# A change to a kernel

A Trainium2 kernel in raw Bass. Each change is traced through the code before it is run; then its result is given, and at the end why.

## The inputs

From the reference program:

~~~python
D_MODEL = 1024
BATCH = 1
SEQ = 512
DEPTH = 2
N_MIXERS = 3
POOL_WINDOWS = (2, 4, 8, 16)
POOL_GROUPS = len(POOL_WINDOWS)
POOL_GROUP_DIM = D_MODEL // POOL_GROUPS
SGU_CHUNK = 128
SGU_WIDTH = D_MODEL
SGU_HEAD_DIM = 128
SGU_HEADS = SGU_WIDTH // SGU_HEAD_DIM
MLA_HEADS = 16
MLA_Q_LORA = 256
MLA_KV_LORA = 128
MLA_NOPE = 128
MLA_ROPE = 64
MLA_V = 128
ROPE_THETA = 10000.0
Q_BLOCK = 128
D_FF = 4 * D_MODEL
RMS_EPS = 1e-6
LN_EPS = 1e-5
MAX_POS_OFFSET = 4096
N_POOL_LAYERS = len(range(0, DEPTH, N_MIXERS))
N_SGU_LAYERS = len(range(1, DEPTH, N_MIXERS))
N_MLA_LAYERS = len(range(2, DEPTH, N_MIXERS))
DEPTH_2 = 1
HEAD_DIM = 64
D_ATTN = D_MODEL // 2
D_RWKV = D_MODEL - D_ATTN
N_Q_HEADS = D_ATTN // HEAD_DIM
N_KV_HEADS = max(1, N_Q_HEADS // 4)
Q_PER_KV = N_Q_HEADS // N_KV_HEADS
D_KV = N_KV_HEADS * HEAD_DIM
WINDOW = 128
BLOCK = 128
N_BUCKETS = 32
MAX_DISTANCE = 128
N_RWKV_HEADS = D_RWKV // HEAD_DIM
LORA_DECAY = 64
LORA_ICLR = 64
LORA_GATE = 128
def setup_inputs(seed=0):
    out = dict(first_inputs(seed))
    for name, value in second_inputs(seed + 1).items():
        if name != "x":
            out[name + "_2"] = value
    return out
def setup_inputs(seed=0):
    import zlib
    import numpy as np
    out = dict(_drawn_inputs(seed))
    spreads = {}
    factors = {'sgu_ln_g': 2.818,
     'sgu_ln_b': 8.0,
     'norm_mix_post_2': 3.461,
     'norm_ffn_pre_2': 3.413,
     'norm_ffn_post_2': 4.987,
     'sinks_2': 8.0,
     'ln_x_g_2': 4.145,
     'ln_x_b_2': 4.465,
     'conv_b_2': 3.446}
    for name, (base, spread) in spreads.items():
        noise = np.random.default_rng([zlib.crc32(name.encode()), seed]).standard_normal(out[name].shape)
        drawn = base * np.exp(spread * noise) if base else spread * noise
        out[name] = __import__('jax').numpy.asarray(drawn.astype(out[name].dtype))
    for name, factor in factors.items():
        out[name] = (out[name] * factor).astype(out[name].dtype)
    return out
~~~

## The kernel

This version passes the check below. Parts that the changes do not touch are left out, as marked.

~~~python
import math
from contextlib import ExitStack
import numpy as np
import concourse.bass as bass
from concourse import mybir
F32 = mybir.dt.float32
FR = mybir.dt.float32r
ACT = mybir.ActivationFunctionType
ALU = mybir.AluOpType
AX = mybir.AxisListType.X
PE, ACTE, DVE, SP = (mybir.EngineType.PE, mybir.EngineType.Activation, mybir.EngineType.DVE,
                     mybir.EngineType.SP)
P = 128
D = 1024
DT = D // P
T = 512
DFF = 4096
POOL_WINDOWS = (2, 4, 8, 16)
RMS_EPS = 1e-6
LN_EPS = 1e-5
GN_EPS = 64e-5
EXP_M_HALF = math.exp(-0.5)
MASKED = -1e30
VECS = [("c", 8), ("ada_b", 96), ("norm_mix_g", 16), ("norm_mlp_g", 16), ("pool_scale", 8),
# ... lines 25 to 28 left out
VEC_AT = {}
# ... lines 30 to 34 left out
CONSTS = [("ident", 128), ("head_ones", 128), ("reverse", 128), ("tril_T", 128), ("level0", 128),
          ("levels_T", 6 * 128), ("pair_masks", 256), ("chunk_start", 512), ("pool_inv", 64)]
CONST_AT = {}
_at = 0
# ... lines 39 to 41 left out
CONST_COLS = _at
def constants():
# ... lines 44 to 46 left out
    def put(name, a, k=0):
        out[:, CONST_AT[name] + k:CONST_AT[name] + k + a.shape[1]] = a
# ... lines 49 to 53 left out
    def lower(b):
        return (row // (2 * b) == col // (2 * b)) & (row % (2 * b) >= b) & (col % (2 * b) < b)
    put("level0", lower(1))
    for n in range(6):
        put("levels_T", lower(2 ** n).T, n * P)
    put("pair_masks", same & (row < col))
    put("pair_masks", same & (row <= col), P)
    put("chunk_start", np.broadcast_to(np.arange(T) % 64 != 0, (P, T)))
    t = np.arange(16)
    for g, w in enumerate(POOL_WINDOWS):
        put("pool_inv", np.broadcast_to((1.0 / np.minimum(t + 1.0, w)).astype(np.float32), (P, 16)), 16 * g)
    table = np.zeros((33, 384), np.float32)
    for i in range(383):
# ... lines 67 to 75 left out
class Counter:
    def __init__(self, nc, name):
        self.sem = nc.alloc_semaphore(name)
        self.n = 0
        self.loop = None
    def after(self, ins, by=1):
        ins.then_inc(self.sem, by)
        self.n += by
        return (self, self.n, self.loop)
class Loop:
    def __init__(self, nc, turns, per, engines):
        self.nc, self.turns, self.per, self.engines = nc, turns, per, engines
    def __enter__(self):
        self.base = {c: c.n for c in self.per}
        for c in self.per:
            c.loop = self
        self.fori = self.nc.Fori(0, self.turns, engines=self.engines)
        self.i = self.fori.__enter__()
        return self
    def __exit__(self, *e):
        self.fori.__exit__(*e)
        if e[0]:
            return
        for c, per in self.per.items():
            assert c.n == self.base[c] + per, (c.sem, c.n - self.base[c], per)
            c.n = self.base[c] + per * self.turns
            c.loop = None
def wait(eng, *marks):
    for counter, n, loop in marks:
        if loop is not None and counter.loop is loop:
            eng.wait_ge(counter.sem, loop.i * loop.per[counter] + n)
        elif loop is not None:
            eng.wait_ge(counter.sem, n + loop.per[counter] * (loop.turns - 1))
        else:
            eng.wait_ge(counter.sem, n)
def before(mark):
    counter, n, loop = mark
    return (counter, n - loop.per[counter], loop)
def program(nc, t, out, stop=None):
    pe, act, dve, pool = (Counter(nc, n) for n in ("pe_done", "act_done", "dve_done", "pool_done"))
    hi_made, lo_made, slab_used = (Counter(nc, n) for n in ("hi_made", "lo_made", "slab_used"))
    landed = [nc.alloc_semaphore(f"slab_landed{i}") for i in range(2)]
    te, se, ve, ge, sy = nc.tensor, nc.scalar, nc.vector, nc.gpsimd, nc.sync
    te.sem_inc(slab_used.sem, 1)
    slab_used.n = 1
    def sb(name, shape, dt=F32):
        return nc.sbuf_tensor(name, shape, dt)
    def alloc(name, shape, dt=F32):
        return nc.alloc_sbuf_tensor(name, shape, dt)
# ... lines 125 to 140 left out
    bank = nc.alloc_psum_tensor("bank", [P, 8, 512], F32)
    def cst(name, k=0, n=None):
        a = CONST_AT[name] + k
        return const[:, a:a + (n or dict(CONSTS)[name])]
    def col(name, k):
        return vec[:, VEC_AT[name] + k:VEC_AT[name] + k + 1]
    ident = cst("ident")
    slabs = {"sent": 0, "split": 0, "used": 0}
    limit = {None: 999, "pool": 0, "mlp0": 33, "sgu": 45, "block1": 77, "attn": 87, "scan": 87, "mix": 87,
             "mixer": 91}[stop]
    def send(src, index=None, base=None):
# ... lines 152 to 158 left out
        else:
            sy.wait_ge(hi_made.sem, index * 2 + (s - 1))
            sy.wait_ge(lo_made.sem, index * 2 + (s - 1))
        parts = src if isinstance(src, list) else [(slice(0, 512), src)]
        if len(parts) == 1:
            a = parts[0][1]
            parts = [(0, 2, slice(0, 512), a[:, 0:2]), (2, 4, slice(0, 512), a[:, 2:4])]
        else:
            parts = [(0, 4, c, a) for c, a in parts]
# ... lines 168 to 170 left out
    def rows(w, k, cols):
        return w[512 * k:512 * k + 512, cols].rearrange("(k p) n -> p k n", p=P)
    def send_linear(w, kslabs, groups, k0=0):
        for g in groups:
            for k in range(kslabs):
                send(rows(w, k0 + k, slice(512 * g, 512 * g + 512)))
    def send_loop(turns, source):
        s0 = slabs["sent"]
# ... lines 179 to 203 left out
    TOTAL_SLABS = 2 * 32 + 8 + 4 + 10 + 4 + 32 + 16
    def slab_products(moving, banks, free, ready, first, last, weights_stationary=True):
        s = slabs["used"]
        slot = s % 2
# ... lines 208 to 215 left out
        for n, k in order:
            tile = slice(P * n, P * n + P)
            if first and k == 0:
                wait(te, *free[n])
# ... lines 220 to 227 left out
            for j, (a, b) in enumerate(three):
                mm = te.matmul(bank[:, banks[n]], a, b, start=first and k == 0 and j == 0,
                               stop=last and k == 3 and j == 2)
            if last and k == 3 and n < 3:
                full.append(pe.after(mm))
        full.append(slab_used.after(mm))
        slabs["used"] += 1
        return full
    def step(*args, **kw):
        if slabs["split"] < TOTAL_SLABS:
            split_next()
        return slab_products(*args, **kw)
    def slab_loop(turns, per):
        per = {**per, hi_made: 2, lo_made: 2, slab_used: 2}
        return Loop(nc, turns, per, [PE, ACTE, DVE])
    def end_loop(turns):
        for k in ("split", "used"):
            slabs[k] += 2 * (turns - 1)
    PROJ_GROUPS = (4, 2, 3, 1, 0)
    def all_slabs():
# ... lines 248 to 258 left out
        for half in range(2):
            w = t["w_ffn_up_2"]
            send_loop(8, lambda k, i: [
                (slice(256 * v, 256 * v + 256),
                 w[512 * k:512 * k + 512, bass.ds(i * 256 + (2048 * half + DFF * v), 256)]
                 .rearrange("(k p) n -> p k n", p=P)) for v in range(2)])
            send_linear(t["w_ffn_down_2"], 4, range(2), k0=4 * half)
        assert stop or slabs["sent"] == TOTAL_SLABS
    def act_(*a, **k):
        return act.after(se.activation(*a, **k))
    def tt(o, a, b, op):
        return dve.after(ve.tensor_tensor(o, a, b, op))
    def ts(o, a, s1, s2, op0, op1=None):
        return dve.after(ve.tensor_scalar(o, a, s1, s2, op0, op1) if op1 else ve.tensor_scalar(o, a, s1, None, op0))
    def stt(o, a, s, b, op0, op1):
        return dve.after(ve.scalar_tensor_tensor(out=o, in0=a, scalar=s, in1=b, op0=op0, op1=op1))
    rstd_bank = bank[:, 5]
    norm = {"read": []}
    class Rms:
        def __init__(self, src, sq, free=()):
            self.src, self.sq, self.k, self.marks = src, sq, 0, []
            wait(se, *free)
            wait(te, *free)
        def add(self, *ready):
            k = self.k
            wait(se, *ready)
            if k >= 4:
                wait(se, self.marks[k - 4])
            square = act_(self.sq[:, k % 4], self.src[:, k], ACT.Square)
            wait(te, square)
            for j in range(4):
                mm = te.matmul(bank[:, 4, j:j + 1], self.sq[:, k % 4, P * j:P * j + P], mean_ones[:, 0:1],
                               start=k == 0 and j == 0, stop=k == DT - 1, skip_group_check=True)
            self.marks.append(pe.after(mm))
            self.k += 1
        def end(self):
            wait(se, self.marks[-1])
            root = act_(rstd_rows[:, :], bank[:, 4, 0:4], ACT.Sqrt, bias=eps[:, 0:1])
            wait(ve, root)
            inv = dve.after(ve.reciprocal(rstd_rows[:, :], rstd_rows[:, :]))
            wait(ve, inv)
            diag = tt(rstd_diag[:, :, :], ident.unsqueeze(1).broadcast_to([P, 4, P]),
                      rstd_rows[:, :].unsqueeze(2).broadcast_to([P, 4, P]), ALU.mult)
            wait(te, diag, *norm["read"])
            return pe.after(te.matmul(rstd_bank, ones[:, :], rstd_diag[:, :, :].rearrange("p j t -> p (j t)"),
                                      start=True, stop=True))
# ... lines 305 to 309 left out
        def scale(k):
            if k >= 2:
                wait(ve, *done[k - 2])
            return stt(tmp[:, k % 2], src[:, k], g(k), rstd_bank, ALU.mult, ALU.mult)
# ... lines 314 to 331 left out
    def split_into(hi, lo, src, ready):
        wait(se, *ready)
        made = act_(hi, src, ACT.Copy)
        wait(ve, made, *ready)
        return (made, tt(lo, src, hi.bitcast(F32), ALU.subtract))
    def dump(ap, marks):
        s = nc.alloc_semaphore("dumped")
        wait(se, *marks)
        n = P * ap.shape[1] * ap.shape[2]
        se.dma_start(out.rearrange("a t f -> (a t f)")[0:n].rearrange("(p k t) -> p k t", p=P, k=ap.shape[1]), ap).then_inc(s, 16)
        se.wait_ge(s, 16)
    nobody = ()
    def modv(layer, part, k):
        a = 54 * layer + 8 * part + k
        return mod[:, a:a + 1]
    ident_in, const_in, x_in, vec_in, pool_w_in = (nc.alloc_semaphore(n) for n in ("ident_in", "const_in", "x_in", "vec_in", "pool_w_in"))
    ADA_RING = 3
    ada_landed = [nc.alloc_semaphore(f"ada_landed{i}") for i in range(ADA_RING)]
    with sb("x_rows", [P, 4, D]) as x_rows, sb("vec_rows", [P, 4, P]) as vec_rows, \
# ... lines 351 to 358 left out
        rel_in, table_out = (nc.alloc_semaphore(n) for n in ("rel_in", "table_out"))
# ... lines 360 to 362 left out
        ge.dma_start(buckets, t["buckets"]).then_inc(rel_in, 16)
        ge.dma_start(sink[:, :], t["sinks_2"].broadcast_to([P, 8])).then_inc(rel_in, 16)
        ge.dma_start(pool_w[:, :, :, :].rearrange("p g k n -> p (g k) n"),
                     t["pool_w"][0].rearrange("g (k p) n -> p (g k) n", p=P)).then_inc(pool_w_in, 16)
# ... lines 367 to 404 left out
        def ada_arrives(eng, g):
            eng.wait_ge(ada_landed[g % ADA_RING], 16 * (g // ADA_RING + 1))
# ... lines 407 to 418 left out
            def sum_on_pe(n=len(acc_used) - 1):
                wait(te, m)
                for c in range(4):
                    mm = te.matmul(bank[:, 6, 4 * g + c:4 * g + c + 1], a[:, P * c:P * c + P], ones[:, 0:1],
                                   start=True, stop=True)
                acc_used[n] = pe.after(mm)
                return acc_used[n]
# ... lines 426 to 443 left out
        def ada_row_turned(g):
            wait(te, row_copied[g])
            for c in range(4):
                mm = te.matmul(bank[:, 7, 4 * g + c:4 * g + c + 1], ada_row[0:1, row_at[g], P * c:P * c + P],
                               ones[0:1, 0:1], start=True, stop=True)
            rows_turned.append(pe.after(mm))
            return rows_turned[-1]
        def mod_columns(a, b, source, mark):
            wait(ve, mark, vec_ready)
            m = tt(mod[:, a:b], bank[:, source, a:b], vec[:, VEC_AT["ada_b"] + a:VEC_AT["ada_b"] + b], ALU.add)
            wait(ve, m)
            return m
        def gains(at, scale_at, norm_at):
            m = stt(gain[:, at:at + 8], mod[:, scale_at:scale_at + 8], 1.0, vec[:, norm_at:norm_at + 8], ALU.add, ALU.mult)
            wait(ve, m)
            return m
# ... lines 460 to 492 left out
        for g, window in enumerate(POOL_WINDOWS):
# ... lines 494 to 497 left out
            while w < window:
                if w > 1:
                    wait(ve, last)
                last = tt(sums[:, a, :, 16:], source[:, :, 16:], source[:, :, 16 - w:16 + T - w], ALU.add)
                source = sums[:, a]
                a, w = 1 - a, 2 * w
            wait(ve, last)
            mean = stt(pooled[:, 2 * g:2 * g + 2], source[:, :, 16:], 1.0 / window, hg, ALU.mult, ALU.subtract)
            inv_count = cst("pool_inv", 16 * g, 16).unsqueeze(1).broadcast_to([P, 2, 16])
            wait(ve, made[7])
            last = tt(tmp[:, :, 0:16], source[:, :, 16:32], inv_count, ALU.mult)
            wait(ve, mean, last)
            pooled_ready.append(tt(pooled[:, 2 * g:2 * g + 2, 0:16], tmp[:, :, 0:16], hg[:, :, 0:16], ALU.subtract))
        sum11 = ada_on_dve(11)
# ... lines 512 to 541 left out
        marks = []
# ... lines 543 to 558 left out
    def quarters(hi, lo, n):
        return [(hi[:, 4 * k:4 * k + 4], lo[:, 4 * k:4 * k + 4]) for k in range(n)]
    class AdaSecond:
        def __init__(self, ring, acc):
            self.ring, self.acc = ring, acc
            self.landed = [nc.alloc_semaphore(f"ada1_landed{i}") for i in range(2)]
            self.added = Counter(nc, "ada1_added")
            self.summed = Counter(nc, "ada1_summed")
            ve.sem_inc(self.added.sem, 2)
            self.added.n = 2
            self.cleared = dve.after(ve.memset(acc[:, :], 0.0))
            wait(te, self.cleared)
            self.per = {dve: 29, self.added: 4, self.summed: 1}
            self.half = 0
        def load(self, loop, units):
            turn = loop.i + 4 * self.half
            for u in units:
                if u < 2:
                    self.start = self.added.n if u == 0 else self.start
                wait(se, (self.added, self.start + u - 1, loop))
                se.dma_start(self.ring[:, u % 2], t["ada_w"][1, :, bass.ds(turn * 768 + 192 * u, 192)]
                             .rearrange("(k p) n -> p k n", p=P)).then_inc(self.landed[u % 2], 16)
        def add(self, loop, units):
            turn = loop.i + 4 * self.half
            for u in units:
                ve.wait_ge(self.landed[u % 2], turn * 32 + 16 * (u // 2 + 1))
                part = self.acc[:, 192 * u:192 * u + 192]
                m = ts(part, self.ring[:, u % 2, 0], c_act[:, 0:1], None, ALU.mult)
                for k in range(1, 8):
                    wait(ve, m)
                    ins = ve.scalar_tensor_tensor(out=part, in0=self.ring[:, u % 2, k], scalar=c_act[:, k:k + 1],
                                                  in1=part, op0=ALU.mult, op1=ALU.add)
                    m = (dve if k < 7 else self.added).after(ins)
        def columns(self, offset):
            for c in range(6):
                mm = te.matmul(bank[:, 7, c:c + 1], self.acc[:, P * c:P * c + P], ones[:, 0:1], start=True, stop=True)
            summed = self.summed.after(mm)
            wait(ve, summed)
            b = VEC_AT["ada_b"]
            if isinstance(offset, int):
                return tt(mod[:, 48 + offset:54 + offset], bank[:, 7, 0:6], vec[:, b + 42 + offset:b + 48 + offset], ALU.add)
            return tt(mod[:, bass.ds(offset + 48, 6)], bank[:, 7, 0:6], vec[:, bass.ds(offset + (b + 42), 6)], ALU.add)
        def sum_before(self, loop):
            wait(te, (self.added, self.added.n, loop), (dve, dve.n + 1 - loop.per[dve], loop))
            self.columns(loop.i * 6 + 24 * self.half)
        def finish(self):
            wait(te, (self.added, self.added.n, None), (dve, dve.n, None))
            return self.columns(48)
    def mlp(layer, norm_x, h_hi, h_lo, u_hi, u_lo, sq, free, extra=None):
# ... lines 608 to 610 left out
        for half in range(2):
            more = extra.per if extra else {}
            own = {pe: 3, act: 8, dve: 8}
            with slab_loop(4, {**own, **{c: n + own.get(c, 0) for c, n in more.items()}}) as loop:
                relus = [(act, act.n + 2 * n + 1 - 8, loop) for n in range(4)]
                if extra:
# ... lines 617 to 646 left out
            def add_to_x(o, n):
                return stt(xT[:, o], bank[:, n], modv(layer, 5, o), xT[:, o], ALU.mult, ALU.add)
# ... lines 649 to 670 left out
    with sb("u", [P, DT, T]) as u, sb("v", [P, 4, D]) as v, sb("sq_c", [P, 4, T]) as sq, \
# ... lines 672 to 674 left out
        ws_in = nc.alloc_semaphore("ws_in")
# ... lines 676 to 691 left out
        wait(ve, turned)
        masked = tt(wsT[:, :, :], bank[:, 4:6].rearrange("p b (h t) -> p (b h) t", h=4),
                    cst("tril_T").unsqueeze(1).broadcast_to([P, DT, P]), ALU.mult)
        for q in range(2):
            mm = te.matmul(bank[:, 6 + q], ones[0:1, :], bs_row[0:1, 512 * q:512 * q + 512], start=True, stop=True)
        spread = pe.after(mm)
        wait(se, spread)
        bs_ready = act_(bs[:, :], bank[:, 6:8].rearrange("p b n -> p (b n)"), ACT.Copy)
        wait(te, masked, bs_ready)
        for q in range(2):
            mm = te.matmul(bank[:, 6 + q], ones[:, :], wsT[:, 4 * q:4 * q + 4].rearrange("p h t -> p (h t)"),
# ... lines 703 to 705 left out
        for hh in range(DT):
            part = slice(P * hh, P * hh + P)
            qs_ready = stt(bs[:, part], bank[:, 6 + hh // 4, P * (hh % 4):P * (hh % 4) + P],
                           col("sgu_ln_b", hh), bs[:, part], ALU.mult, ALU.add)
        v_ready = []
        for n in range(4):
# ... lines 712 to 721 left out
        for n in range(4):
            v_ready.append(ts(v[:, n], v[:, n], mv[:, n, 0:1], mv[:, n, 1:2], ALU.subtract, ALU.mult))
        wait(te, masked)
        wait(ve, qs_ready, *u_ready)
        gated, mix_free = [], [(), ()]
        for hh in range(DT):
# ... lines 728 to 736 left out
            mixed = stt(tmp[:, hh % 2].rearrange("p (n t) -> p n t", n=4), bank[:, b].rearrange("p (n t) -> p n t", n=4),
                        col("sgu_ln_g", hh),
                        bs[:, P * hh:P * hh + P].unsqueeze(1).broadcast_to([P, 4, P]), ALU.mult, ALU.add)
            mix_free[hh % 2] = (mixed,)
            wait(ve, mixed)
# ... lines 742 to 767 left out
    def ms(name, shape, dt=F32):
        return mixer.enter_context(nc.sbuf_tensor(name, shape, dt, side="right"))
# ... lines 770 to 773 left out
    attnT = ms("attnT", [P, 4, T])
    bT = ms("bT", [P, 4, T])
    gT = ms("gT", [P, 4, T])
    bonus = ms("bonus", [P, 4, T])
# ... lines 778 to 780 left out
    cum = z_stack.enter_context(nc.sbuf_tensor("cum", [P, 4, T], F32, side="right"))
    inv_rows = z_stack.enter_context(nc.sbuf_tensor("inv_rows", [P, 4, 4, 2], F32, side="right"))
    zT = z_stack.enter_context(nc.sbuf_tensor("zT", [P, 2, T], F32, side="right"))
    qT = q_stack.enter_context(nc.sbuf_tensor("qT", [P, 4, T], F32, side="right"))
    kT = q_stack.enter_context(nc.sbuf_tensor("kT", [P, T], F32, side="right"))
    vT = q_stack.enter_context(nc.sbuf_tensor("vT", [P, T], F32, side="right"))
# ... lines 787 to 797 left out
    lora_in = nc.alloc_semaphore("lora_in")
    bias_in = nc.alloc_semaphore("bias_in")
# ... lines 800 to 810 left out
    R = {}
    def after_z():
        wait(se, *proj[18:20])
        R["z"] = (act_(zT[0:64, 0], zT[0:64, 0], ACT.Tanh), act_(zT[:, 1], zT[:, 1], ACT.Sigmoid))
    def turn_bias():
        te.wait_ge(bias_in, 16)
        wait(te, *proj)
        for q in range(4):
            mm = te.matmul(bank[:, q], cst("reverse"), bias_rev[:, 2 * q:2 * q + 2].rearrange("p h j -> p (h j)"),
                           start=True, stop=True)
        m = pe.after(mm)
        wait(ve, m)
        R["bias"] = dve.after(ve.tensor_copy(bias[:, :, :].rearrange("p (b h) j -> p b (h j)", b=4), bank[:, 0:4]))
    def loras():
# ... lines 825 to 836 left out
        for i in range(4):
            R["cum"] = dve.after(ve.tensor_tensor_scan(cum[:, i], cst("chunk_start"), cum[:, i], 0.0, ALU.mult, ALU.add))
    def rates():
        wait(te, R["d"])
        for i in range(4):
            mm = te.matmul(bank[:, 4 + i], lora[64:128, 0, P * i:P * i + P], zT[64:128, 0], start=True, stop=True)
        m = pe.after(mm)
        wait(se, m)
        for i in range(4):
            R["a"] = act_(aT[:, i], bank[:, 4 + i], ACT.Sigmoid, bias=col("a0_2", i))
    kk = ar[:, :, 0]
    def norms():
# ... lines 849 to 854 left out
        for j in range(4):
            for i in range(4):
                a = 8 * j + 2 * i
                mm = te.matmul(bank[:, 4, a:a + 2], sc[:, i, P * j:P * j + P], cst("head_ones")[:, 0:P:64],
                               start=True, stop=True)
        m = pe.after(mm)
# ... lines 861 to 868 left out
        m = dve.after(ve.tensor_copy(spread_inv.rearrange("p j i (h d) -> p (j i h) d", h=2),
                                     rows2.unsqueeze(2).broadcast_to([P, 32, 64])))
        R["spread"] = m
        R["root"] = root
    def norms_back():
        wait(te, R["spread"])
        for i in range(4):
            for j in range(4):
                mm = te.matmul(bank[:, 4 + i, P * j:P * j + P], spread_inv[:, j, i], ident, start=True, stop=True)
        m = pe.after(mm)
        wait(ve, m)
        R["kk"] = tt(kk, kk, bank[:, 4:8], ALU.mult)
    def keys():
        wait(ve, R["a"], R["root"])
        for i in range(4):
            m1 = ts(sc[:, i], aT[:, i], col("k_a_2", i), one_less[:, 14 + i:15 + i], ALU.mult, ALU.add)
        wait(ve, m1)
        R["k"] = tt(kkT[:, :, :], kkT[:, :, :], sc[:, :, :], ALU.mult)
        wait(ve, R["kk"])
        R["b"] = tt(bT[:, :, :], kk, aT[:, :, :], ALU.mult)
    def bonuses():
        wait(ve, R["k"], *proj[6:10])
        for i in range(4):
            m3 = stt(sc[:, i], rT[:, i], col("r_k_2", i), kkT[:, i], ALU.mult, ALU.mult)
        R["m3"] = m3
        wait(te, m3, R["kk"])
        for i in range(4):
            mm = te.matmul(bank[:, 4 + i], cst("head_ones"), sc[:, i], start=True, stop=True)
        m = pe.after(mm)
        wait(ve, m, *proj[14:18])
        R["bonus"] = tt(bonus[:, :, :], bank[:, 4:8], vvT[:, :, :], ALU.mult)
    kk4, cum4 = (a.rearrange("p i (c s) -> p i c s", s=64) for a in (kk, cum[:, :, :]))
    def exponentials():
        wait(se, R["b"], R["k"])
        R["e3"] = act_(aT[:, :, :], cum[:, :, :], ACT.Exp, scale=-1.0)
        wait(se, R["e3"])
        R["e1"] = act_(cum[:, :, :], cum[:, :, :], ACT.Exp)
    def with_decay():
        wait(ge, R["e3"])
        R["B"] = pool.after(ge.tensor_tensor(bT[:, :, :], bT[:, :, :], aT[:, :, :], ALU.mult))
        wait(ge, R["m3"])
        R["K"] = pool.after(ge.tensor_tensor(kkT[:, :, :], kkT[:, :, :], aT[:, :, :], ALU.mult))
        wait(ge, R["e1"])
        for i in range(4):
            R["A"] = pool.after(ge.tensor_tensor(kk4[:, i, :, 1:], kk4[:, i, :, 1:], cum4[:, i, :, 0:63], ALU.mult))
        R["R"] = pool.after(ge.tensor_tensor(rT, rT, cum[:, :, :], ALU.mult))
        R["pc"] = pool.after(ge.tensor_copy(pc[:, :, :], cum4[:, :, :, 63]))
    def gates():
        wait(te, R["bonus"])
        for i in range(4):
            mm = te.matmul(bank[:, 4 + i], lora[:, 1, P * i:P * i + P], zT[:, 1], start=True, stop=True)
        m = pe.after(mm)
        wait(se, m, R["K"])
        R["g"] = act_(gT[:, :, :], bank[:, 4:8], ACT.Copy)
    def evacuate(o, n):
        if o < 6:
            return act_(dest[o], bank[:, n], ACT.Copy, scale=0.125 if o < 4 else 1.0)
        here = act_(dest[o], bank[:, n], ACT.Copy, scale=one_less[:, o - 6:o - 5])
        wait(ve, here)
        return stt(dest[o][:, 1:], bank[:, n, 0:T - 1], col("rwkv_shift_mix_2", o - 6),
                   dest[o][:, 1:], ALU.mult, ALU.add)
    beside = {(1, 1): [loras], (2, 0): [rates], (3, 0): [norms], (3, 1): [norms_back],
              (4, 0): [keys], (4, 1): [exponentials, bonuses, with_decay]}
    for place, g in enumerate(PROJ_GROUPS):
        for k, m in enumerate(quarters(h_hi, h_lo, 2)):
            full = step(m, range(4), free, ready[4 * k:4 * k + 4] if place == 0 else None, k == 0, k == 1)
            for f in beside.get((place, k), ()):
                f()
        for n in range(4):
# ... lines 938 to 960 left out
    M = [{} for _ in range(8)]
    def read(it, what):
        return (M[it][what],) if it >= 0 else ()
    score_bank = (0, 6)
    def score(it):
        n, half = divmod(it, 2)
        j0 = 128 if n == 0 else 0
        r0 = 64 * half
        wait(te, *read(it - 2, "biased"))
        for i in range(4):
            mm = te.matmul(bank[:, score_bank[half] + i // 2, 256 * (i % 2) + j0:256 * (i % 2) + 256],
                           qT[r0:r0 + 64, i, P * n:P * n + P],
                           kT[r0:r0 + 64, P * n - P + j0:P * n + P], start=True, stop=True)
        M[it]["scored"] = pe.after(mm)
# ... lines 975 to 996 left out
    def take(it):
        n, half = divmod(it, 2)
        r0 = 64 * half
        wait(se, M[it]["summed"])
        M[it]["got"] = act_(attnT[r0:r0 + 64, :, P * n:P * n + P],
                            bank[r0:r0 + 64, 4 + half].rearrange("p (i t) -> p i t", i=4), ACT.Copy)
    def softmax_end(it):
# ... lines 1004 to 1012 left out
        wait(ve, rec)
        probs = tt(s, s, sm[:, 3].unsqueeze(2).broadcast_to([P, 4, 256 - j0]), ALU.mult)
        wait(te, probs, v_ready, *read(it - 1, "copied"))
        for q in range(j0 // 128, 2):
# ... lines 1017 to 1040 left out
    softmax.close()
    if stop == "attn":
        return dump(attnT[:, :, :], attn_ready)
    q_stack.close()
    z_stack.close()
    bonus_ready, g_ready = R["bonus"], R["g"]
    ready = [*attn_ready, M[7]["copied"], M[7]["turned"], R["A"], R["B"], R["K"], R["R"], R["pc"], bonus_ready, g_ready]
    o_rows = ms("o_rows", [P, 4, 8, 64])
    with sb("kend", [P, 2, 4, P]) as kend, sb("rows", [P, 3, 4, P]) as rows_, sb("m_b", [P, 8, 2, P]) as m_b, \
            sb("m_k", [P, 8, 2, P]) as m_k, sb("xx", [P, 8, 2, P]) as xx, sb("ct", [P, 8, P]) as ct, \
            sb("t1", [P, 8, P]) as t1, sb("zneg", [P, 512]) as zneg, sb("vz", [P, 2, 4, P]) as vz, \
            sb("state", [P, 4, P]) as state, sb("scaled", [P, 4, P]) as scaled:
        for e in (te, ve, se, ge):
            wait(e, *ready)
        zero = dve.after(ve.memset(state[:, :, :], 0.0))
        state_ready = [zero]
        halves = [slice(0, 64), slice(64, 128)]
        w = tmp[:, :].rearrange("p h (i d) -> p h i d", i=4)
        clear_w = dve.after(ve.memset(w, 0.0))
        clear = dve.after(ve.memset(vz[:, :, :, :], 0.0))
        wait(se, clear_w, clear)
        def padded(o, src, scale=1.0):
            for hp in range(2):
                cc = slice(64 * hp, 64 * hp + 64)
                m = act_(o[:, hp, :, cc], src[:, :, cc], ACT.Copy, scale=scale)
            return m
        last = {"w": [], "o": [], "z": [], "all": []}
        k_rows, b_rows, v_rows = rows_[:, 0], rows_[:, 1], rows_[:, 2]
        heads = [(4 * hp + i, slice(64 * hp, 64 * hp + 64), i) for hp in range(2) for i in range(4)]
        masks = cst("pair_masks").unsqueeze(1).broadcast_to([P, 2, 256])
        def per_head(a):
            return a.unsqueeze(1).broadcast_to([P, 4, P])
        def pair_products(stationary, first_bank, hp, tok):
            for g, rr, i in heads[4 * hp:4 * hp + 4]:
                mm = te.matmul(bank[:, first_bank + i // 2, 256 * (i % 2):256 * (i % 2) + 256],
                               stationary[rr, i, tok], ar[rr, i, :, tok], start=True, stop=True)
            return pe.after(mm)
        def masked_pairs(out_, first_bank, hp):
            for b in range(2):
                m = tt(out_[:, 4 * hp + 2 * b:4 * hp + 2 * b + 2].rearrange("p g a t -> p g (a t)"),
                       bank[:, first_bank + b].rearrange("p (g c) -> p g c", g=2), masks, ALU.mult)
            return m
        for j in range(4):
            tok = slice(P * j, P * j + P)
            mb, mn, pairs = [None] * 2, [None] * 2, [None] * 2
            x_ready_ = [None, None]
            wait(te, *last["w"])
            pairs[0] = pair_products(bT, 6, 0, tok)
            wait(te, *last["o"])
            pairs[1] = pair_products(bT, 4, 1, tok)
            wait(te, *last["z"], *state_ready)
            for hp in range(2):
                for g, rr, i in heads[4 * hp:4 * hp + 4]:
                    mm = te.matmul(bank[:, 2 * hp, P * i:P * i + P], ar[rr, i, 0, tok], bT[rr, i, tok], start=True, stop=True)
                mn[hp] = pe.after(mm)
            wait(ve, *last["all"])
            for hp in range(2):
                g4 = slice(4 * hp, 4 * hp + 4)
                wait(ve, pairs[hp])
                mb[hp] = masked_pairs(m_b, 6 - 2 * hp, hp)
                wait(ve, mn[hp], mb[hp])
                a1 = tt(xx[:, g4, 0], bank[:, 2 * hp].rearrange("p (g t) -> p g t", g=4), per_head(cst("level0")), ALU.mult)
                a2 = tt(xx[:, g4, 1], m_b[:, g4, 0], per_head(cst("levels_T", 0, P)), ALU.mult)
                wait(ve, a1, a2)
                x_ready_[hp] = tt(xx[:, g4], ident.unsqueeze(1).unsqueeze(1).broadcast_to([P, 4, 2, P]), xx[:, g4], ALU.subtract)
            wait(te, *last["all"])
            for q, src in enumerate((kkT, bT)):
                kend_ready = tt(kend[:, q].rearrange("p i (c s) -> p i c s", c=2),
                                src[:, :, tok].rearrange("p i (c s) -> p i c s", c=2),
                                pc[:, :, 2 * j:2 * j + 2].unsqueeze(3).broadcast_to([P, 4, 2, 64]), ALU.mult)
            marks = {"mk": [], "rows": []}
            def beside_level(level):
                if level in (1, 2):
                    hp = level - 1
                    wait(te, *marks["mk"])
                    made = pair_products(kkT, 6, hp, tok)
                    wait(ve, made)
                    marks["mk"] = [masked_pairs(m_k, 6, hp)]
                elif level == 3:
                    wait(te, kend_ready, *marks["mk"])
                    for q in range(2):
                        for i in range(4):
                            mm = te.transpose(bank[:, 6 + q, P * i:P * i + P], kend[:, q, i], ident)
                    turned = pe.after(mm)
                    wait(se, turned)
                    marks["rows"] = [act_(rows_[:, 0:2].rearrange("p q i d -> p q (i d)"), bank[:, 6:8], ACT.Copy)]
                elif level == 4:
                    wait(te, *marks["rows"])
                    for i in range(4):
                        mm = te.transpose(bank[:, 6, P * i:P * i + P], vvT[:, i, tok], ident)
                    turned = pe.after(mm)
                    wait(se, turned)
                    marks["rows"].append(act_(rows_[:, 2].rearrange("p i d -> p (i d)"), bank[:, 6], ACT.Copy))
                    marks["rows"].append(padded(vz, bank[:, 6].rearrange("p (i d) -> p i d", i=4)))
            t_done, y_done = [(), ()], [(), ()]
            for level in range(1, 6):
                t_ready = [None, None]
                for hp in range(2):
                    g4 = slice(4 * hp, 4 * hp + 4)
                    wait(ge, mb[hp], *t_done[hp])
                    c_ready = pool.after(ge.tensor_tensor(ct[:, g4], m_b[:, g4, 0], per_head(cst("levels_T", P * level, P)), ALU.mult))
                    wait(te, c_ready, x_ready_[hp])
                    for i in range(4):
                        g = 4 * hp + i
                        mm = te.matmul(bank[:, hp, P * i:P * i + P], ct[:, g], xx[:, g, 0], start=True, stop=True)
                    t_done[hp] = (pe.after(mm),)
                    wait(se, *t_done[hp], *y_done[hp])
                    t_ready[hp] = act_(t1[:, g4].rearrange("p g t -> p (g t)"), bank[:, hp], ACT.Copy)
                for hp in range(2):
                    g4 = slice(4 * hp, 4 * hp + 4)
                    wait(te, t_ready[hp])
                    for i in range(4):
                        g, b = 4 * hp + i, 2 + 2 * hp + i // 2
                        if level < 5:
                            te.matmul(bank[:, b, 256 * (i % 2):256 * (i % 2) + P], xx[:, g, 1], t1[:, g], start=True, stop=True)
                        mm = te.matmul(bank[:, b, 256 * (i % 2) + P:256 * (i % 2) + 256], t1[:, g], xx[:, g, 1], start=True, stop=True)
                    y_done[hp] = (pe.after(mm),)
                    wait(ve, *y_done[hp])
                    y = bank[:, 2 + 2 * hp:4 + 2 * hp].rearrange("p b (g a t) -> p (b g) a t", g=2, a=2)
                    if level < 5:
                        x_ready_[hp] = tt(xx[:, g4], xx[:, g4], y, ALU.subtract)
                    else:
                        x_ready_[hp] = tt(xx[:, g4, 1], xx[:, g4, 1], y[:, :, 1], ALU.subtract)
                beside_level(level)
            wait(te, *marks["rows"], *marks["mk"], *x_ready_)
            def with_values(b, part):
                for i in range(4):
                    for hp in range(2):
                        mm = te.matmul(bank[:, b, P * i:P * i + P], m_k[:, 4 * hp + i, part], vz[:, hp, i],
                                       start=i == 0 and hp == 0, stop=False, skip_group_check=True)
                return pe.after(mm)
            def keys_part(cp):
                for i in range(4):
                    te.matmul(bank[:, 2 + cp, P * i:P * i + P], k_rows[halves[cp], i], v_rows[halves[cp], i],
                              start=i == 0, stop=False, skip_group_check=True)
            o_done = []
            with_values(6, 0)
            for cp in range(2):
                half = halves[cp]
                wait(te, *state_ready)
                for i in range(4):
                    mm = te.matmul(bank[:, 6 + cp, P * i:P * i + P], ar[:, i, 0, tok], state[:, i], start=False, stop=i == 3, skip_group_check=True)
                w_done = pe.after(mm)
                for i in range(4):
                    mm = te.matmul(bank[:, 4 + cp, P * i:P * i + P], ar[:, i, 1, tok], state[:, i], start=True, stop=True)
                o_done.append(pe.after(mm))
                wait(se, w_done)
                w_ready = padded(w, bank[:, 6 + cp].rearrange("p (i d) -> p i d", i=4))
                wait(te, w_ready)
                if cp:
                    wait(te, z_ready)
                for i in range(4):
                    for hp in range(2):
                        mm = te.matmul(bank[:, 0, P * i:P * i + P], xx[:, 4 * hp + i, 1], w[:, hp, i],
                                       start=hp == 0, stop=hp == 1)
                z_done = pe.after(mm)
                wait(se, z_done)
                z_ready = act_(zneg[half, :], bank[half, 0], ACT.Copy, scale=-1.0)
                keys_part(cp)
                c = 2 * j + cp
                wait(ve, *state_ready)
                keep = tt(scaled[:, :, :], state[:, :, :], pc[:, :, c:c + 1].broadcast_to([P, 4, P]), ALU.mult)
                wait(te, z_ready)
                for i in range(4):
                    mm = te.matmul(bank[:, 2 + cp, P * i:P * i + P], b_rows[half, i], zneg[half, P * i:P * i + P], start=False, stop=i == 3, skip_group_check=True)
                s_done = pe.after(mm)
                wait(ve, s_done, keep)
                state_ready = []
                for hp in range(2):
                    rr = slice(64 * hp, 64 * hp + 64)
                    state_ready.append(tt(state[rr, :, rr], scaled[rr, :, rr],
                                          bank[rr, 2 + cp].rearrange("p (i d) -> p i d", i=4)[:, :, rr], ALU.add))
                if cp == 0:
                    with_values(7, 0)
                    vz_read = with_values(1, 1)
            wait(se, z_ready, vz_read)
            z_padded = padded(vz, zneg[:, :].rearrange("p (i d) -> p i d", i=4))
            wait(te, z_padded)
            for i in range(4):
                for hp in range(2):
                    mm = te.matmul(bank[:, 1, P * i:P * i + P], m_b[:, 4 * hp + i, 1], vz[:, hp, i], start=False, stop=i == 3 and hp == 1, skip_group_check=True)
            inner = pe.after(mm)
            orow = o_rows[:, j].rearrange("p h d -> p (h d)")
            wait(se, *o_done)
            e = [act_(orow[halves[cp]], bank[halves[cp], 4 + cp], ACT.Copy) for cp in range(2)]
            wait(ve, inner, *e)
            o_sum = tt(orow, orow, bank[:, 1], ALU.add)
            last = {"w": [w_ready], "o": e, "z": [z_ready], "all": [o_sum, *state_ready, inner, z_ready, *e]}
            wait(ge, inner)
    if stop == "scan":
        return dump(o_rows[:, :, :, :].rearrange("p j h d -> p j (h d)"), last["all"])
    m_hi = ms("m_hi", [P, DT, T], FR)
    m_lo = ms("m_lo", [P, DT, T], FR)
    with sb("o_sq", [P, 4, 8, 64]) as o_sq, sb("gs", [P, 2, 4, 8]) as gs, sb("oT", [P, 4, T]) as oT:
        o32, q32 = (a[:, :, :, :].rearrange("p j h d -> p (j h) d") for a in (o_rows, o_sq))
        mu, var = (gs[:, q].rearrange("p j h -> p (j h)") for q in range(2))
        def spread32(a):
            return a.unsqueeze(2).broadcast_to([P, 32, 64])
        wait(ve, *last["all"])
        m = dve.after(ve.tensor_reduce(mu, o32, AX, ALU.add))
        wait(ve, m)
        m = ts(mu, mu, 1.0 / 64, None, ALU.mult)
        wait(ve, m)
        m = tt(o32, o32, spread32(mu), ALU.subtract)
        wait(se, m)
        s2 = act_(q32, o32, ACT.Square)
        wait(ve, s2)
        m = dve.after(ve.tensor_reduce(var, q32, AX, ALU.add))
        wait(se, m)
        root = act_(var, var, ACT.Sqrt, scale=1.0 / 64, bias=eps[:, 2:3])
        wait(ve, root)
        m = dve.after(ve.reciprocal(var, var))
        wait(ve, m)
        m = tt(o32, o32, spread32(var), ALU.mult)
# ... lines 1255 to 1269 left out
    with sb("mixed", [P, DT, T]) as mixed:
        sq = ar[:, :, :, :].rearrange("p i a t -> p (i a) t")
        wait(se, *mix_ready[7])
        wait(te, *last["all"])
        norm_mix = Rms(mixed, sq, ())
        mixed_ready = project(quarters(m_hi, m_lo, 2), 2, [[turned, m]] * 4, mix_ready,
# ... lines 1276 to 1293 left out
    with sb("f_hi", [P, DT, T], FR) as h_hi, sb("f_lo", [P, DT, T], FR) as h_lo, \
# ... lines 1295 to 1300 left out
        CW, CB = VEC_AT["conv_w_2"], VEC_AT["conv_b_2"]
# ... lines 1302 to 1314 left out
                    def cw(tap):
                        return vec[:, bass.ds(place + (CW + 64 * tap), 1)]
# ... lines 1317 to 1334 left out
            def add_to_f(o, n):
                if half == 0:
                    return dve.after(ve.tensor_copy(f[:, o], bank[:, n]))
                return tt(f[:, o], f[:, o], bank[:, n], ALU.add)
# ... lines 1339 to 1342 left out
    sqf = finish.enter_context(nc.sbuf_tensor("sq_f", [P, DT, T], F32))
    rows_out = finish.enter_context(nc.sbuf_tensor("rows_out", [P, 4, D], F32))
# ... lines 1345 to 1361 left out
    stored = nc.alloc_semaphore("stored")
# ... lines 1363 to 1365 left out
WEIGHTS = ["ada_w", "pool_w", "sgu_w_in", "sgu_w_s", "sgu_b_s", "sgu_w_out", "mlp_w1", "mlp_w2",
           "w_decay_up_2", "w_iclr_up_2", "w_gate_up_2", "w_out_2", "w_ffn_up_2", "w_ffn_down_2", "w_in_2",
           "rel_bias_2", "sinks_2"]
ONE_LAYER = ["sgu_w_in", "sgu_w_out", "w_decay_up_2", "w_iclr_up_2", "w_gate_up_2", "w_out_2",
# ... lines 1370 to 1384 left out
def declared(nc, arrays):
    t = {n: nc.dram_tensor(f"in_{n}", a.shape, mybir.dt.from_np(a.dtype), kind="ExternalInput").ap()
         for n, a in arrays.items()}
    t["scratch"] = nc.dram_tensor("bias_table", (8, 384), F32, kind="Internal").ap()
    return t, nc.dram_tensor("out", (1, T, D), F32, kind="ExternalOutput").ap()
def kernel(**inputs):
    import concourse.bacc as bacc
    from concourse.bass_utils import run_bass_kernel_spmd
    arrays = laid_out(inputs)
    nc = bacc.Bacc("TRN2", target_bir_lowering=False, num_devices=1)
    program(nc, *declared(nc, arrays))
    r = run_bass_kernel_spmd(nc, [{f"in_{n}": a for n, a in arrays.items()}], core_ids=[0])
    return r.results[0]["out"]
~~~

## The check

Each version is built for the chip and then run in the instruction-level simulator with its race detector on. The run must end, and the outputs must be finite and agree with the reference within bounds. A version can fail by a data race, a semaphore race, a deadlock, NaN or inf, wrong values, a read of memory that it has not written, or a refusal by the build. The simulator fills memory that was never written with NaN and refuses most reads of bytes that still belong to an earlier tile.

## Change 1, to the kernel above

~~~diff
--- before.py
+++ after.py
@@ -1064,10 +1064,9 @@
                 cc = slice(64 * hp, 64 * hp + 64)
                 m = act_(o[:, hp, :, cc], src[:, :, cc], ACT.Copy, scale=scale)
             return m
-        last = {"w": [], "o": [], "z": [], "all": []}
+        last = {"o": [], "z": [], "all": []}
         k_rows, b_rows, v_rows = rows_[:, 0], rows_[:, 1], rows_[:, 2]
         heads = [(4 * hp + i, slice(64 * hp, 64 * hp + 64), i) for hp in range(2) for i in range(4)]
-        masks = cst("pair_masks").unsqueeze(1).broadcast_to([P, 2, 256])
         def per_head(a):
             return a.unsqueeze(1).broadcast_to([P, 4, P])
         def pair_products(stationary, first_bank, hp, tok):
@@ -1075,21 +1074,19 @@
                 mm = te.matmul(bank[:, first_bank + i // 2, 256 * (i % 2):256 * (i % 2) + 256],
                                stationary[rr, i, tok], ar[rr, i, :, tok], start=True, stop=True)
             return pe.after(mm)
-        def masked_pairs(out_, first_bank, hp):
-            for b in range(2):
-                m = tt(out_[:, 4 * hp + 2 * b:4 * hp + 2 * b + 2].rearrange("p g a t -> p g (a t)"),
-                       bank[:, first_bank + b].rearrange("p (g c) -> p g c", g=2), masks, ALU.mult)
-            return m
+        def masked(out_, first_bank, hp, part):
+            return tt(out_[:, 4 * hp:4 * hp + 4, part],
+                      bank[:, first_bank:first_bank + 2].rearrange("p b (g a t) -> p (b g) a t", g=2, a=2)[:, :, part],
+                      per_head(cst("pair_masks", P * part, P)), ALU.mult)
         for j in range(4):
             tok = slice(P * j, P * j + P)
             mb, mn, pairs = [None] * 2, [None] * 2, [None] * 2
             x_ready_ = [None, None]
-            wait(te, *last["w"])
-            pairs[0] = pair_products(bT, 6, 0, tok)
-            wait(te, *last["o"])
-            pairs[1] = pair_products(bT, 4, 1, tok)
-            wait(te, *last["z"], *state_ready)
+            pairs[0] = last["pairs"] if j else pair_products(bT, 6, 0, tok)
+            wait(te, *last["z"], *last["o"], *state_ready)
             for hp in range(2):
+                if hp:
+                    pairs[1] = pair_products(bT, 4, 1, tok)
                 for g, rr, i in heads[4 * hp:4 * hp + 4]:
                     mm = te.matmul(bank[:, 2 * hp, P * i:P * i + P], ar[rr, i, 0, tok], bT[rr, i, tok], start=True, stop=True)
                 mn[hp] = pe.after(mm)
@@ -1097,12 +1094,14 @@
             for hp in range(2):
                 g4 = slice(4 * hp, 4 * hp + 4)
                 wait(ve, pairs[hp])
-                mb[hp] = masked_pairs(m_b, 6 - 2 * hp, hp)
+                mb[hp] = masked(m_b, 6 - 2 * hp, hp, 0)
                 wait(ve, mn[hp], mb[hp])
                 a1 = tt(xx[:, g4, 0], bank[:, 2 * hp].rearrange("p (g t) -> p g t", g=4), per_head(cst("level0")), ALU.mult)
                 a2 = tt(xx[:, g4, 1], m_b[:, g4, 0], per_head(cst("levels_T", 0, P)), ALU.mult)
                 wait(ve, a1, a2)
                 x_ready_[hp] = tt(xx[:, g4], ident.unsqueeze(1).unsqueeze(1).broadcast_to([P, 4, 2, P]), xx[:, g4], ALU.subtract)
+            for hp in range(2):
+                mb_r = masked(m_b, 6 - 2 * hp, hp, 1)
             wait(te, *last["all"])
             for q, src in enumerate((kkT, bT)):
                 kend_ready = tt(kend[:, q].rearrange("p i (c s) -> p i c s", c=2),
@@ -1112,10 +1111,11 @@
             def beside_level(level):
                 if level in (1, 2):
                     hp = level - 1
-                    wait(te, *marks["mk"])
+                    wait(te, mb_r, *marks["mk"])
                     made = pair_products(kkT, 6, hp, tok)
                     wait(ve, made)
-                    marks["mk"] = [masked_pairs(m_k, 6, hp)]
+                    masked(m_k, 6, hp, 0)
+                    marks["mk"] = [masked(m_k, 6, hp, 1)]
                 elif level == 3:
                     wait(te, kend_ready, *marks["mk"])
                     for q in range(2):
@@ -1215,6 +1215,8 @@
                     vz_read = with_values(1, 1)
             wait(se, z_ready, vz_read)
             z_padded = padded(vz, zneg[:, :].rearrange("p (i d) -> p i d", i=4))
+            if j < 3:
+                last["pairs"] = pair_products(bT, 6, 0, slice(P * j + P, P * j + 2 * P))
             wait(te, z_padded)
             for i in range(4):
                 for hp in range(2):
@@ -1225,7 +1227,7 @@
             e = [act_(orow[halves[cp]], bank[halves[cp], 4 + cp], ACT.Copy) for cp in range(2)]
             wait(ve, inner, *e)
             o_sum = tt(orow, orow, bank[:, 1], ALU.add)
-            last = {"w": [w_ready], "o": e, "z": [z_ready], "all": [o_sum, *state_ready, inner, z_ready, *e]}
+            last = {"pairs": last.get("pairs"), "o": e, "z": [z_ready], "all": [o_sum, *state_ready, inner, z_ready, *e]}
             wait(ge, inner)
     if stop == "scan":
         return dump(o_rows[:, :, :, :].rearrange("p j h d -> p j (h d)"), last["all"])
~~~

### Trace

1. Hunks in order.
 - `last` loses key "w" and the `masks` broadcast goes.
 - `masked_pairs`, two DVE products of one bank each, becomes `masked(out_, first_bank, hp, part)`: one DVE product over two banks and one 128-column part.
 - Top of the j loop: `pairs[0]` (banks 6, 7) comes from `last["pairs"]` when j > 0. One TensorE wait on "z", "o" and state replaces three. `pairs[1]` (banks 4, 5) is issued between the bank 0 and bank 2 products.
 - `mb[hp]` covers part 0 only. Part 1 of both halves is done in a new loop after both `x_ready_`, with mark `mb_r`.
 - `beside_level`: TensorE waits `mb_r` in levels 1 and 2, and `m_k` takes two products.
 - Tail: for j < 3, the next chunk's `pairs[0]` is issued into banks 6, 7 before `wait(te, z_padded)`.
 - `last` is rebuilt with "pairs".

2. Shapes and names. Output `m_b[:, g4, part]` is [128, 4, 128]. The bank view `"p b (g a t) -> p (b g) a t"` has steps 512 for b and 256 for g with g = 2, so (b g) merges to one step of 256 and count 4; part selects columns 0..127 or 128..255. The mask is `cst("pair_masks", P * part, P)`: part 0 gets columns 0..127 (`row < col`) and part 1 columns 128..255 (`row <= col`), the halves that the old 256-wide mask held. One PSUM input and one SBUF input suit VectorE. The name `masked` earlier held a mark in the same function; its printed uses there precede the def. These values agree.

3. Key lookup. At j = 0 the conditional takes the call and never touches the missing key. At the end of j = 0, 1, 2 `last["pairs"]` is set on the old dict and carried by `last.get("pairs")`. At j = 3 the mark carried is stale and nothing in the scan reads it again.

4. Could the early pair products overwrite banks 6, 7 while ACT still reads them? For cp = 0, `padded(w, bank[:, 6...])` reads bank 6; for cp = 1 it reads bank 7. TensorE passes `wait(te, w_ready)` in both turns, before the bank 0 product. The tail call follows on the same queue, with w_ready of cp = 1 already met. Earlier writers of 6 and 7 are TensorE's own. Closed by `wait(te, w_ready)`. `bT` and `ar` were finished before the scan began, by the waits on `ready`.

5. Are banks 4, 5 and 0, 2 free at the top? `last["o"]` = e covers the reads of 4 and 5; `last["z"]` covers bank 0; `state_ready` covers the reads of 2 and 3. All are met before the first product, so j = 1 and j = 3 start clean. At j = 0 the z and o lists are empty, and state is the memset mark.

6. m_b reuse: part 1 of the next chunk overwrites what `inner` reads. `wait(ve, *last["all"])` includes inner, and precedes every `masked` call of the chunk. Closed.

7. Banks 6, 7 at level 1: the new part 1 read of hp = 0 is on DVE. `beside_level(1)` does `wait(te, mb_r, *marks["mk"])` before `pair_products(kkT, 6, hp, tok)`. mb_r is the later of the two part 1 products, so its counter value covers both. Level 2 waits for the level 1 `mk` mark, itself the last of two. Closed for 6 and 7.

8. Does the same wait protect banks 4, 5, which the hp = 1 part 1 product reads? `masked(m_b, 6 - 2 * hp, hp, 1)` with hp = 1 has first_bank 4, reading columns 128..255 and 384..511 of banks 4 and 5. The next TensorE writer of those banks is the level loop: `b = 2 + 2 * hp + i // 2`, so hp = 1 gives b = 4 for i = 0, 1 and b = 5 for i = 2, 3. At level 1 it writes `256 * (i % 2)` onward 128 columns, and then `256 * (i % 2) + P` onward 128 columns: exactly the part 1 columns. `beside_level(level)` is called after that whole loop body, so the mb_r wait comes after these writes on the TensorE queue.

9. What else could order the level 1 write after the read? TensorE's waits since the pairs: `*last["all"]` (old chunk, or empty at j = 0), `c_ready` (pool), `x_ready_[0]`, `x_ready_[1]`, then `t_ready[hp]`.
 - c_ready follows `wait(ge, mb[hp], *t_done[hp])`; mb is now part 0.
 - x_ready_[1] is the subtraction issued on DVE before the new part 1 loop. Its counter value is smaller than both part 1 marks: starting from n at x_ready_[1], part 1 of hp = 0 gives n+1 and mb_r is n+2.
 - t_ready[1] is an ACT copy that waits for t_done[1] and an empty y_done.
 None reaches n+2. In the old code both masked products of banks 4, 5 preceded x_ready_[1] on DVE, so the x_ready_[1] wait covered them.

10. DVE's later `wait(ve, *y_done[hp])` orders only the subtraction after the product, not the earlier read before the write. For j = 0, after x_ready_[1] DVE still has two 512-element PSUM products to run, while TensorE does four hp = 1 products, ACT copies t1, and TensorE continues with the y products of hp = 0 and hp = 1. Which arrives first is left to engine speed. The same pair recurs at j = 1, 2, 3. The Trainium skill's PSUM page says that nothing arbitrates between two engines on a bank and quadrant, and that PSUM is to be semaphore-guarded by bank and quadrant; a TensorE write against a VectorE read is its collision case.

11. Remaining places. With hp = 0, y goes to banks 2, 3, and the bank 2 input of hp = 1 is read by a1 before x_ready_[1]. TensorE has met that wait, because the hp = 1 t products precede the y products. Bank 0 at level 1 is covered by x_ready_[0] in the same way. kend is unchanged, and its reader waits for kend_ready. The m_b part 1 reader `inner` comes long after mb_r was waited for in level 1.

12. Weighing: the shapes, the prefetch into banks 6, 7 and the reuse of m_b all close. The unordered pair is VectorE's part 1 read of banks 4, 5 against TensorE's level 1 hp = 1 writes to the same columns. It exists on every schedule as a missing order, whichever engine gets there first, so a detector of unordered accesses should report it. Wrong values would only follow where the write lands first. No wait cycle was found. Forecast: a data race on PSUM banks 4 and 5 in the first chunk.

Verdict before the run: it fails with a data race (chance of passing: 5 in 100).

### Result

The version failed with a data race.

~~~text
PsumBankConflict: PSUM bank conflict (core 0): PE WRITE(bank) and the earlier DVE READ(bank) both use PSUM bank 4, partitions 0-31, and nothing orders them: the earlier instruction is DVE instruction #855 and engine PE is only synchronized with DVE instructions through #853.
Prior Instruction I-8046 : DVE TensorTensor out=[dt.float32@m_b_set+1152:[[2048, 128], [256, 4], [1, 128]]] in=[dt.float32@bank_set+2176:[[4096, 128], [256, 4], [1, 128]], dt.float32@const_set+1536:[[2240, 128], [0, 4], [1, 128]]] op=AluOpType.mult  update:S[dve_done]++1
Current Instruction I-8081 :  PE Matmult wait:S[act_done]>=361 out=[dt.float32@bank_set+2048:[[4096, 128], [1, 128]]] in=[dt.float32@t1_set+512:[[1024, 128], [1, 128]], dt.float32@xx_set+1152:[[2048, 128], [1, 128]]] start_tensor_calc=True stop_tensor_calc=True tile_size=(128, 128) tile_position=(0, 0) 
~~~

## Trying a fix

Steps 8 and 9 found this fault: #855 is `mb_r`, #853 is `x_ready_[1]`, and I-8081 is the first level 1 product of hp = 1 in bank 4. The repair has to order `mb_r` before the hp = 1 writes of `xx`-by-`t1` products to banks 4 and 5.

~~~diff
--- before.py
+++ after.py
@@ -1149,5 +1149,5 @@
                 for hp in range(2):
                     g4 = slice(4 * hp, 4 * hp + 4)
-                    wait(te, t_ready[hp])
+                    wait(te, t_ready[hp], *((mb_r,) if hp else ()))
                     for i in range(4):
                         g, b = 4 * hp + i, 2 + 2 * hp + i // 2
~~~

TensorE now waits for the last part 1 product before its first level 1 write to banks 4 and 5; later levels repeat a wait already met. `mb_r` needs only pair products queued earlier on TensorE, so no wait cycle arises, and no counter changes. Banks 6 and 7 keep their own wait, and bank 2 is covered by `x_ready_[1]`. The remaining risk is a fault hidden so far in the tail prefetch or a left-out line using `masked`. Chance of passing: 92 in 100.

The patched version passed the check.

The run confirms that ordering `mb_r` before the hp = 1 products in banks 4 and 5 removes the race; the patched version was not run on a chip. The patch cures the fault. The words "needs only pair products" above are too narrow: on the DVE queue `mb_r` also stands behind the waits on `mn` and on `last["all"]`. No wait cycle follows, because the work behind those marks is queued before the level loop and TensorE has already waited for `x_ready_[1]`, which stands behind the same waits. The patch gives up only the overlap of those products with the part 1 reads at level 1; the hp = 0 products need no such wait, and later levels repeat one already met. The split masks and the prefetch stay, though neither was tested alone.

## Why change 1 failed

The Trainium skill's PSUM page decides the case: a TensorE write and a VectorE read of one bank and quadrant at once raise `PSUM_COLLISION`, and the hardware does not arbitrate, so an order between them has to come from a semaphore. Before the change, `masked_pairs` read both parts ahead of `x_ready_`, whose wait covered them. A chip would be harmed whenever the two overlap; that timing was not run.

The trace in hindsight. Steps 8 and 9 decided it. The write reported covers columns 0..127 of bank 4, while the read starts at column 128. The conflict is by bank, so the exact-column overlap of step 8 was not needed.

Step 12 has false words: "Wrong values would only follow where the write lands first" does not hold on a chip. By the same PSUM page, a read that collides with another engine's access to the bank and quadrant mostly returns wrong data, at disjoint columns too. Its "the same columns" is true of some of the writes but narrower than the pair reported.

The patched version passes with the prefetch into banks 6 and 7 in place, which agrees with step 4.

To carry over. When a PSUM read is moved later than the mark on which the bank's next writer waits, check that some wait of that writer, placed before its next write to the bank after the data being read, covers the moved read, directly or through another engine's wait.
